# Two-layer conditioned transformer encoder with FFN, gMLP and attention sublayers

A Trainium2 kernel in Tile, and a series of changes to it. Each change is traced through the code, then its result is given.

The kernel runs six residual sublayers on two 128-row tiles, `X[0]` and `X[1]`, and streams weights through `rawp` into high and low halves in `unitp`. Each `gemm_pass` walks a list of weight units, accumulates three products per `k` slice in PSUM, and calls `tick` after each unit. `tick` advances a clock that runs deferred steps from `late`, prepares coming weights, and issues adaLN sums at the rate that `step` sets. Transposes, splits, modulation, attention scores and small loads are mostly placed by lags in this clock, with `flush` as a fallback when a tile is missing. Slots in the pools are reused under tracked dependencies, so an earlier tile's last reader must not wait, directly or through an engine's written order, on the later tile that needs its slot.

## The inputs

The reference program's inputs, by name, type and shape:

~~~text
x: float32 [1, 256, 1024]
c: float32 [1, 1024]
w_ada: float32 [2, 1024, 9216]
b_ada: float32 [2, 9216]
ln_g: float32 [2, 3, 1024]
ln_b: float32 [2, 3, 1024]
ffn_gu: float32 [2, 2, 1024, 5632]
ffn_down: float32 [2, 2, 2816, 1024]
gmlp_w_in: float32 [1, 1024, 4096]
gmlp_b_in: float32 [1, 4096]
gmlp_ln_g: float32 [1, 2048]
gmlp_ln_b: float32 [1, 2048]
gmlp_w_s: float32 [1, 8, 128, 128]
gmlp_b_s: float32 [1, 8, 128]
gmlp_w_out: float32 [1, 2048, 1024]
w_ada_kv: float32 [1024, 2048]
b_ada_kv: float32 [2048]
w_kv: float32 [1024, 2048]
attn_w_q: float32 [1, 1024, 1024]
attn_rel_bias: float32 [1, 16, 320]
attn_w_o: float32 [1, 1024, 1024]
~~~

## The kernel

This version passes the check below.

~~~python
from contextlib import ExitStack
import concourse.bass as bass
import concourse.tile as tile
from concourse import mybir
from concourse.masks import make_identity
from concourse._compat import with_exitstack
F32 = mybir.dt.float32
F32R = mybir.dt.float32r
AF = mybir.ActivationFunctionType
ALU = mybir.AluOpType
AX = mybir.AxisListType
P = 128
D = 1024
SEQ = 256
NT = SEQ // P
KD = D // P
D_FF = 2816
GH = 2048
NG = 8
NH = 16
HD = 64
CH = 64
NREL = 320
RELW = 384
ALPHA = 4.0 ** 0.25
EPS = 1e-5
NEG = -1.0e30
HALVES = (0, 512, 1024)
ENDS = [HALVES, (0, 512, 768, 1024)]
N_RAW = 6
N_UNIT = 11
N_BIG = 18
LAG_A = 3
LAG_H = (4.5, 5)
LAG_H2 = 2
LAG_R = ((18, 22), (18, 22))
LAG_S = 1
LAG_HL = 2
LAG_K = 8
LAG_W = 8
LAG_T = 1.5
LAG_V = ((5, 8, 28, 32), (5, 9, 30, 36))
AHEAD = 6
AHEAD_H = 8
LAG_G = 8
N_WARM = (6, 28)
COLS = [(0, 1), (0, 0), (0, 4), (0, 3), (0, 7), (0, 6), (1, 1), (1, 0), ("kv", 1), ("kv", 0),
        (1, 4), (1, 3), (1, 7), (1, 6)]
N_MODS = len(COLS)
COLS += [(l, m) for l in range(2) for m in (2, 5, 8)]
SUMS = [(0, 2), (0, 4), (0, 3), (0, 5), (0, 7), (0, 6), (0, 8), (1, 1), (1, 0), ("kv", 1), ("kv", 0),
        (1, 2), (1, 4), (1, 3), (1, 5), (1, 7), (1, 6), (1, 8)]
@with_exitstack
def encoder_kernel(ctx, tc, a, out):
    nc = tc.nc
    ET = mybir.EngineType
    PSUM = bass.MemoryType.PSUM
    pool = lambda name, bufs, **kw: ctx.enter_context(tc.tile_pool(name=name, bufs=bufs, **kw))
    const = pool("const", 1)
    rawp = pool("rawp", N_RAW)
    unitp = pool("unitp", N_UNIT)
    htp = pool("htp", 8)
    bigp = pool("bigp", N_BIG)
    xp = pool("xp", 1)
    rowp = pool("rowp", 1)
    gatep = pool("gatep", 2)
    dramp = pool("dramp", 2, space=bass.MemoryType.DRAM)
    sgp = pool("sgp", 5)
    ap_ = pool("ap", 4)
    bcp = pool("bcp", 2)
    smp = pool("smp", 4)
    modp = pool("modp", 6)
    ps = pool("ps", 6, space=PSUM)
    pt = pool("pt", 2, space=PSUM)
    uid = [0]
    def nm(s):
        uid[0] += 1
        return f"{s}_{uid[0]}"
    c_row = const.tile([P, D], F32, name="c_row")
    c_raw = const.tile([P, KD], F32, name="c_raw")
    nc.sync.dma_start(out=c_raw, in_=a["c"].rearrange("o (p j) -> (o p) j", j=KD))
    X = [xp.tile([P, D], F32, name=f"X{t}") for t in range(NT)]
    c_act = const.tile([P, KD], F32, name="c_act")
    bcol = const.tile([P, len(COLS), KD], F32, name="bcol")
    ident = const.tile([P, P], F32, name="ident")
    make_identity(nc, ident)
    nc.scalar.activation(c_act, c_raw, AF.Silu)
    mhalf = const.tile([P, 1], F32, name="mhalf")
    nc.vector.memset(mhalf, -0.5)
    lncols = const.tile([P, 2, 6, KD], F32, name="lncols")
    bs_sb = const.tile([P, NG], F32, name="bs_sb")
    wsT = const.tile([P, NG, P], F32, name="wsT")
    def load_first():
        nc.sync.dma_start(out=bcol, in_=a["b_cols"])
        for sl in (slice(0, N_MODS, 2), slice(N_MODS, None)):
            nc.gpsimd.tensor_scalar(bcol[:, sl], bcol[:, sl], 1.0, None, op0=ALU.add)
    def load_x(t):
        nc.sync.dma_start(out=X[t], in_=a["x"][t * P:(t + 1) * P, :])
    def load_small():
        nc.sync.dma_start(out=lncols, in_=a["lncols"])
        nc.sync.dma_start(out=bs_sb, in_=a["b_sT"])
        nc.sync.dma_start(out=wsT, in_=a["w_sT"])
        nc.gpsimd.memset(wsT[CH:P, :, 0:CH], 0.0)
    def load_raw(srcs, p=None, tag="raw"):
        raw = (p or rawp).tile([P, D], F32, tag=tag, name=nm("raw"))
        for view, src in srcs(raw):
            nc.sync.dma_start(out=view, in_=src)
        count["loads"] += 1
        return raw
    def load_col(ci, j):
        return load_raw(lambda raw: [(raw, a["w_cols"][ci, j * P:(j + 1) * P, :])])
    def column(ci, j, m, raw):
        nc.vector.tensor_tensor_reduce(out=raw, in0=raw, in1=c_row, scale=1.0,
                                       scalar=bcol[:, ci, j:j + 1], op0=ALU.mult, op1=ALU.add,
                                       accum_out=m[:, j:j + 1])
    mods = {}
    count = {"loads": 0}
    vec = {}
    def sum_step(key, j):
        ci = COLS.index(key)
        if j == 0:
            vec[key] = modp.tile([P, KD], F32, tag="mod", name=nm("mod"))
        column(ci, j, vec[key], load_col(ci, j))
        if j == KD - 1:
            if ci < N_MODS:
                mods[key] = vec[key]
            else:
                finish_gate(key, vec[key])
    gates = []
    def finish_gate(key, m):
        if key[1] != 5:
            nc.vector.tensor_scalar(m, m, 0.5, None, op0=ALU.mult)
        row = dramp.tile([1, D], F32, tag="grow", name=nm("grow"))
        nc.gpsimd.dma_start(out=row.rearrange("o (p j) -> (o p) j", j=KD), in_=m)
        def load():
            g = gatep.tile([P, D], F32, tag="gate", name=nm("gate"))
            nc.sync.dma_start(out=g, in_=row.partition_broadcast(P))
            mods[key] = g
        gates.append((count["loads"] + LAG_G, load))
    def load_gates(all_=False):
        while gates and (all_ or count["loads"] >= gates[0][0]):
            gates.pop(0)[1]()
    sums = [(key, j) for key in SUMS for j in range(KD)]
    ada = {"rate": [(0.0, 0.0)], "credit": 0.0}
    def pump(n, quiet):
        left, rate = ada["rate"][0]
        if not quiet:
            ada["credit"] = min(ada["credit"] + n * rate, 2.0)
        if len(ada["rate"]) > 1:
            ada["rate"][0] = (left - n, rate)
            if left - n <= 0:
                ada["rate"].pop(0)
    def run_sums(full):
        if sums and ada["credit"] >= (2.0 if full else 1.0):
            ada["credit"] -= 1.0
            sum_step(*sums.pop(0))
    def need(*keys):
        while any(k in [k_ for k_, _ in sums] for k in keys):
            sum_step(*sums.pop(0))
    stream = []
    part_ = {}
    ready = {}
    now = {"hi": 0, "lo": 0, "freed": 0, "ahead": 0, "first": 0, "n": 1, "ticks": 1.0, "at": 0.0,
           "next": 0}
    def prep_hi():
        n = now["hi"]
        raw = load_raw(stream[n])
        hi = unitp.tile([P, D], F32R, tag="hi", name=nm("hi"))
        nc.scalar.copy(hi, raw)
        part_[n] = raw, hi
        now["hi"] += 1
    def prep_lo():
        n = now["lo"]
        if n == now["hi"]:
            prep_hi()
        raw, hi = part_.pop(n)
        lo = unitp.tile([P, D], F32R, tag="lo", name=nm("lo"))
        nc.vector.tensor_tensor(lo, raw, hi.bitcast(F32), op=ALU.subtract)
        ready[n] = hi, lo
        now["lo"] += 1
    def prep(to, soon=0):
        free = min(now["freed"] + N_UNIT, len(stream))
        done_ = now["lo"]
        while now["lo"] < min(soon if now["lo"] > done_ else max(int(to), soon), free):
            prep_lo()
        while now["hi"] < min(now["lo"] + 1, free):
            prep_hi()
        return now["lo"] > done_
    def get(n):
        while now["lo"] <= n:
            prep_lo()
        return ready[n]
    def begin(n, ahead=AHEAD):
        now.update(ahead=ahead, first=now["next"], n=n, ticks=NT * n, at=0.0, next=now["next"] + n)
        return range(now["first"], now["next"])
    def row_units(w, k0, nk, c0=0):
        return [lambda raw, k=k: [(raw, w[k * P:(k + 1) * P, c0:c0 + D])]
                for k in range(k0, k0 + nk)]
    def gu_units(w, c0, wd):
        wv = w.rearrange("k (s f) -> k s f", s=2)
        if wd == 512:
            return [lambda raw, k=k: [(raw.rearrange("p (s n) -> p s n", s=2),
                                       wv[k * P:(k + 1) * P, :, c0:c0 + 512])] for k in range(KD)]
        def two(raw, k):
            rv = raw.rearrange("p (q s n) -> p q s n", q=2, s=2)
            return [(rv[:, q], wv[(k + q) * P:(k + q + 1) * P, :, c0:c0 + 256]) for q in range(2)]
        return [lambda raw, k=k: two(raw, k) for k in range(0, KD, 2)]
    def new_accs(nb):
        return [ps.tile([P, 512], F32, tag="ps", name=nm("acc")) for _ in range(nb)]
    def mm_unit(accs, xs, w, ui, nk, k0=0, ns=None, cuts=HALVES):
        wh, wl = w
        nb = len(accs)
        per = 2 if nb == 1 else 1
        for q in range(per):
            k = k0 + ui * per + q
            xh, xl = xs[k]
            cols = [(accs[s][:, :cuts[q + s + 1] - cuts[q + s]], slice(cuts[q + s], cuts[q + s + 1]))
                    for s in (range(nb) if ns is None else ns)]
            for acc, sl in cols:
                nc.tensor.matmul(acc, lhsT=xh, rhs=wh[:, sl], start=k == 0, stop=False)
                nc.tensor.matmul(acc, lhsT=xh, rhs=wl[:, sl], start=False, stop=False)
            for acc, sl in cols:
                nc.tensor.matmul(acc, lhsT=xl, rhs=wh[:, sl], start=False, stop=k == nk - 1)
    late = []
    def after(n, fn, early=False):
        late.append([n, fn, early])
    def flush():
        while late:
            late.pop(0)[1]()
    def tick(n, soon=0, quiet=False, split=True):
        for e in late:
            e[0] -= n
        due = [e for e in late if e[0] <= 0]
        for e in sorted(due, key=lambda e: not e[2]):
            late.remove(e)
            e[1]()
        now["at"] += n
        full = split and prep(now["first"] + now["ahead"] + now["n"] * now["at"] / now["ticks"], soon)
        pump(n, quiet)
        if not quiet:
            run_sums(full)
        load_gates()
    def gemm_pass(t, xs, units, nk, nb=2, accs=None, k0=0, cuts=HALVES, half=None):
        accs = accs or new_accs(nb)
        for ns in ([[s] for s in range(nb)] if half else [None]):
            share = (cuts[ns[0] + 1] - cuts[ns[0]]) / D if ns else 1
            for i, n in enumerate(units):
                mm_unit(accs, xs, get(n), i, nk, k0, ns, cuts)
                if t == NT - 1 and (not ns or ns[0] == nb - 1):
                    now["freed"] = n + 1
                tick(share, n + 3 if t == 0 else 0, half is not None,
                     half is None or t == 0 or (i % 2 == 1 and i < 6))
            if half:
                half(ns[0], accs[ns[0]])
        return accs
    def split4(src, tiles, then, lag=LAG_S):
        hi, lo = tiles
        nc.scalar.copy(hi, src)
        def second():
            nc.vector.tensor_tensor(lo, src, hi.bitcast(F32), op=ALU.subtract)
            then()
        after(lag, second, True)
    def tiles4(hi, lo, n):
        return [(hi[:, q * P:(q + 1) * P], lo[:, q * P:(q + 1) * P]) for q in range(n)]
    def transpose_split(src, n, p, tag, store):
        tp = pt.tile([P, 512], F32, tag="pt", name=nm("tp"))
        for q in range(n):
            nc.tensor.transpose(tp[:, q * P:(q + 1) * P], src[:, q * P:(q + 1) * P], ident)
        hi = p.tile([P, 512], F32R, tag=tag, name=nm("th"))
        lo = p.tile([P, 512], F32R, tag=tag, name=nm("tl"))
        split4(tp[:, :n * P], (hi[:, :n * P], lo[:, :n * P]),
               lambda: store.extend(tiles4(hi, lo, n)))
    def modulated(tp, A, B, js, p, tag, store, lag):
        w = len(js) * P
        hf = sgp.tile([P, 512], F32, tag="sg", name=nm("hf"))
        for i, j in enumerate(js):
            sl = slice(i * P, (i + 1) * P)
            nc.scalar.activation(hf[:, sl], tp[:, sl], AF.Identity,
                                 bias=B[:, j:j + 1], scale=A[:, j:j + 1])
        hi = p.tile([P, 512], F32R, tag=tag, name=nm("hh"))
        lo = p.tile([P, 512], F32R, tag=tag, name=nm("hl"))
        split4(hf[:, :w], (hi[:, :w], lo[:, :w]),
               lambda: store.extend(tiles4(hi, lo, len(js))), lag)
    def make_h(t, half, mods_):
        js = range(half * 4, half * 4 + 4)
        tp = pt.tile([P, 512], F32, tag="pt", name=nm("hp"))
        for i, j in enumerate(js):
            nc.tensor.transpose(tp[:, i * P:(i + 1) * P], X[t][:, j * P:(j + 1) * P], ident)
        (A, B, p, tag, store), *others = mods_
        modulated(tp, A, B, js, p, tag, store[t], LAG_HL)
        if others:
            xs = bigp.tile([P, 512], F32, tag="b", name=nm("xs"))
            nc.scalar.copy(xs, tp)
        for A, B, p, tag, store in others:
            after(LAG_K, lambda A=A, B=B, p=p, tag=tag, store=store:
                  modulated(xs, A, B, js, p, tag, store[t], LAG_S))
    def affine(scl, shift, ln):
        A = modp.tile([P, KD], F32, tag="A", name=nm("A"))
        B = modp.tile([P, KD], F32, tag="B", name=nm("B"))
        g, b = lncols[:, 0, ln, :], lncols[:, 1, ln, :]
        nc.vector.tensor_tensor(A, scl, g, op=ALU.mult)
        nc.vector.tensor_tensor(B, scl, b, op=ALU.mult)
        nc.vector.tensor_tensor(B, B, shift, op=ALU.add)
        return A, B
    def add_y(t, n, acc, gate, first, cuts):
        if gate not in mods:
            need(gate)
            load_gates(True)
        if waiting[t]:
            flush()
        sl = slice(cuts[n], cuts[n + 1])
        w = sl.stop - sl.start
        tmp = sgp.tile([P, w], F32, tag="sg", name=nm("gy"))
        nc.vector.tensor_tensor(tmp, acc[:, :w], mods[gate][:, sl], op=ALU.mult)
        if first:
            nc.vector.scalar_tensor_tensor(X[t][:, sl], X[t][:, sl], ALPHA, tmp,
                                           op0=ALU.mult, op1=ALU.add)
        else:
            nc.vector.tensor_tensor(X[t][:, sl], X[t][:, sl], tmp, op=ALU.add)
    def pieces(x_, cuts):
        return [x_[:, c0:c1] for c0, c1 in zip(cuts, cuts[1:])]
    class Stats:
        def __init__(self, n):
            self.n = 0
            self.st = smp.tile([P, n, 6], F32, tag=f"st{n}", name=nm("st"))
        def add(self, x_):
            nc.vector.bn_stats(out=self.st[:, self.n, :], in_=x_)
            self.n += 1
        def rstd(self):
            mv = smp.tile([P, 2], F32, tag="mv", name=nm("mv"))
            nc.vector.bn_aggr(out=mv, in_=self.st)
            rs = smp.tile([P, 2], F32, tag="rs", name=nm("rs"))
            nc.vector.tensor_scalar(rs[:, 0:1], mv[:, 1:2], EPS, None, op0=ALU.add)
            nc.gpsimd.tensor_tensor(rs[:, 1:2], rs[:, 0:1], mhalf, op=ALU.pow)
            return mv[:, 0:1], rs[:, 1:2]
    lnrow = {}
    def load_lnrow(ln):
        g = rowp.tile([P, D], F32, tag="lng", name=nm("lng"))
        b = rowp.tile([P, D], F32, tag="lnb", name=nm("lnb"))
        nc.sync.dma_start(out=g, in_=a["ln_g"][ln:ln + 1, :].partition_broadcast(P))
        nc.sync.dma_start(out=b, in_=a["ln_b"][ln:ln + 1, :].partition_broadcast(P))
        lnrow[ln] = (g, b)
    waiting = [[], []]
    def residual_affine(t, ln):
        def part(sl):
            g, b = lnrow[ln]
            nc.vector.tensor_tensor(X[t][:, sl], X[t][:, sl], g[:, sl], op=ALU.mult)
            nc.vector.tensor_tensor(X[t][:, sl], X[t][:, sl], b[:, sl], op=ALU.add)
            waiting[t].remove(sl)
        waiting[t] = [slice(i * 512, (i + 1) * 512) for i in range(2)]
        for lag, sl in zip(LAG_R[t], waiting[t]):
            after(lag, lambda sl=sl: part(sl))
    hT = [[], []]
    hkT = [[], []]
    def end_sublayer(t, stats, ln, nxt):
        mu, rs = stats.rstd()
        for x_ in pieces(X[t], HALVES):
            nc.vector.tensor_scalar(x_, x_, mu, rs, op0=ALU.subtract, op1=ALU.mult)
        hT[t] = []
        after(LAG_H[t], lambda: make_h(t, 0, nxt["mods"]))
        def second():
            make_h(t, 1, nxt["mods"])
            residual_affine(t, ln)
            if t == 0:
                after(LAG_W, lambda: load_lnrow(ln))
        after(LAG_H[t] + LAG_H2, second)
    def last_y(t, gate, first, done, cuts=HALVES):
        stats = Stats(len(cuts) - 1)
        def half(n, acc):
            add_y(t, n, acc, gate, first, cuts)
            stats.add(X[t][:, cuts[n]:cuts[n + 1]])
            if n == len(cuts) - 2:
                done(t, stats)
        return half
    def gu_out(t, accs, wd, aT, lag=LAG_A):
        g, u = accs if wd == 512 else (accs[0][:, :wd], accs[0][:, wd:])
        sg = sgp.tile([P, 512], F32, tag="sg", name=nm("sg"))
        nc.scalar.activation(sg[:, :wd], g, AF.Silu)
        def second():
            av = ap_.tile([P, 512], F32, tag="a", name=nm("a"))
            nc.vector.tensor_tensor(av[:, :wd], u, sg[:, :wd], op=ALU.mult)
            after(lag, lambda: transpose_split(av, wd // P, bigp, "b", aT[t]))
        after(LAG_S, second)
    def gu_part(part, aT):
        for c0, wd in part:
            units = begin(KD if wd == 512 else KD // 2)
            for t in range(NT):
                accs = gemm_pass(t, Later(hT, t), units, KD, nb=wd // 256)
                gu_out(t, accs, wd, aT)
    def first_gu_part(w_gu, part, aT):
        units = [gu_units(w_gu, c0, wd) for c0, wd in part]
        warm = pt.tile([P, 512], F32, tag="pt", name=nm("warm"))
        for i in range(N_WARM[0]):
            nc.tensor.transpose(warm[:, i % 4 * P:(i % 4 + 1) * P], ident, ident)
        for n, copy in enumerate((nc.scalar.copy, nc.vector.tensor_copy)):
            warm = pt.tile([P, 512], F32, tag="pt", name=nm("cps"))
            for q in range(4):
                cj = c_act[:, n * 4 + q:n * 4 + q + 1]
                nc.tensor.transpose(warm[:, q * P:(q + 1) * P], cj.to_broadcast([P, P]), ident)
            copy(c_row[:, n * 512:(n + 1) * 512], warm)
        warm = pt.tile([P, 512], F32, tag="pt", name=nm("warm"))
        for i in range(N_WARM[1]):
            nc.tensor.transpose(warm[:, i % 4 * P:(i % 4 + 1) * P], ident, ident)
        accs = [[new_accs(2) for _ in range(NT)], [new_accs(2)]]
        accs[1].append([pt.tile([P, 512], F32, tag="pt", name=nm("acc")) for _ in range(2)])
        sc, sh = (modp.tile([P, KD], F32, tag="mod", name=nm("mod")) for _ in range(2))
        xT = [rowp.tile([P, D], F32, tag=tag, name=nm("xT")) for tag in ("lng", "lnb")]
        cur = {}
        def tiles(k):
            if k % 2 == 0:
                cur["hf"] = sgp.tile([P, 512], F32, tag="sg", name=nm("hf"))
                cur["hi"] = htp.tile([P, 512], F32R, tag="h", name=nm("hh"))
                cur["lo"] = htp.tile([P, 512], F32R, tag="h", name=nm("hl"))
            sl = slice(k % 2 * SEQ, (k % 2 + 1) * SEQ)
            for t in range(NT):
                s_ = slice(sl.start + t * P, sl.start + (t + 1) * P)
                hT[t].append((cur["hi"][:, s_], cur["lo"][:, s_]))
            return cur["hf"][:, sl], (cur["hi"][:, sl], cur["lo"][:, sl])
        def matmuls(gi, k, w):
            wh, wl = w
            pairs = [(hT[t][k], acc, slice(n * 512, (n + 1) * 512))
                     for t in range(NT) for n, acc in enumerate(accs[gi][t])]
            for (xh, _), acc, sl in pairs:
                nc.tensor.matmul(acc, lhsT=xh, rhs=wh[:, sl], start=k == 0, stop=False)
            for (_, xl), acc, sl in pairs:
                nc.tensor.matmul(acc, lhsT=xl, rhs=wh[:, sl], start=False, stop=False)
            for (xh, _), acc, sl in pairs:
                nc.tensor.matmul(acc, lhsT=xh, rhs=wl[:, sl], start=False, stop=k == KD - 1)
        def halves(srcs):
            raw = load_raw(srcs)
            hi = unitp.tile([P, D], F32R, tag="hi", name=nm("hi"))
            lo = unitp.tile([P, D], F32R, tag="lo", name=nm("lo"))
            nc.scalar.copy(hi, raw)
            def second():
                nc.vector.tensor_tensor(lo, raw, hi.bitcast(F32), op=ALU.subtract)
                return hi, lo
            return second
        def load_x(k, n):
            part = slice(k % 4 * SEQ, (k % 4 + n) * SEQ)
            nc.sync.dma_start(out=xT[k // 4][:, part], in_=a["xT"][:, k // 4, part])
        def modulate(k):
            hf, (hi, lo) = tiles(k)
            nc.scalar.activation(hf, xT[k // 4][:, k % 4 * SEQ:(k % 4 + 1) * SEQ], AF.Identity,
                                 bias=sh[:, k:k + 1], scale=sc[:, k:k + 1])
            nc.scalar.copy(hi, hf)
            return hf, lambda: nc.vector.tensor_tensor(lo, hf, hi.bitcast(F32), op=ALU.subtract)
        raws = [load_col(ci, 0) for ci in range(2)]
        load_first()
        load_x(0, 1)
        raw = load_raw(units[0][0], gatep, "gate")
        for ci, m in enumerate((sc, sh)):
            column(ci, 0, m, raws[ci])
        hf, split_h = modulate(0)
        split_h()
        for t in range(NT):
            for n, acc in enumerate(accs[0][t]):
                nc.tensor.matmul(acc, lhsT=hf[:, t * P:(t + 1) * P], rhs=raw[:, n * 512:(n + 1) * 512],
                                 start=True, stop=False)
        second = halves(units[1][0])
        for k in range(1, KD):
            raws = [load_col(ci, k) for ci in range(2)]
            if k == 1 or k % 2 == 0:
                load_x(k, 1 if k == 1 else 2)
            matmuls(1, k - 1, second())
            first = halves(units[0][k])
            for ci, m in enumerate((sc, sh)):
                column(ci, k, m, raws[ci])
            hf, split_h = modulate(k)
            w = first()
            split_h()
            matmuls(0, k, w)
            second = halves(units[1][k])
        w = second()
        prep(1)
        for t in range(NT):
            gu_out(t, accs[0][t], 512, aT, 5 + t)
        matmuls(1, KD - 1, w)
        tick(2, 3)
        for t in range(NT):
            gu_out(t, accs[1][t], 512, aT, 5 + t)
    class Later:
        def __init__(self, store, t):
            self.store, self.t = store, t
        def __getitem__(self, k):
            if k >= len(self.store[self.t]):
                flush()
            return self.store[self.t][k]
    def down_chunks(nk):
        cut = [0, *range(nk % KD or KD, nk + 1, KD)]
        return list(zip(cut, cut[1:]))
    def down(nk, aT, gate, first, done=None, before_last=None, cuts=(HALVES, HALVES)):
        accs = [None] * NT
        for k0, k1 in down_chunks(nk):
            last = k1 == nk
            units = begin(k1 - k0, AHEAD_H if last and done else AHEAD)
            if last and before_last:
                before_last()
            for t in range(NT):
                half = last_y(t, gate, first, done, cuts[t]) if last and done else None
                accs[t] = gemm_pass(t, Later(aT, t), units, nk, len(cuts[t]) - 1, accs[t], k0,
                                    cuts[t], half)
                if last and not done:
                    for n in range(len(cuts[t]) - 1):
                        add_y(t, n, accs[t][n], gate, first, cuts[t])
    def ffn(l, i, gate, done, before_last, parts, start=None, cuts=(HALVES, HALVES)):
        for pi, part in enumerate(parts):
            aT = [[], []]
            if start and pi == 0:
                first_gu_part(a["ffn_gu"][l, i], part[:2], aT)
                start()
                gu_part(part[2:], aT)
            else:
                gu_part(part, aT)
            last = pi == len(parts) - 1
            down(sum(w for _, w in part) // P, aT, gate, pi == 0,
                 done if last else None, before_last if last else None,
                 cuts if last else (HALVES, HALVES))
    def ffn_stream(l, i, parts, skip=0):
        for pi, part in enumerate(parts):
            for c0, wd in part[skip if pi == 0 else 0:]:
                stream.extend(gu_units(a["ffn_gu"][l, i], c0, wd))
            stream.extend(row_units(a["ffn_down"][l, i], part[0][0] // P,
                                    sum(w for _, w in part) // P))
    PARTS1 = [[(c, 512) for c in (0, 512, 1024)], [(1536, 512), (2048, 512), (2560, 256)]]
    PARTS2 = [[(0, 512), (512, 512)], [(1024, 512), (1536, 256)], [(1792, 512), (2304, 512)]]
    def gmlp_stream():
        for c0 in (GH, GH + D):
            stream.extend(row_units(a["w_in"], 0, KD, c0))
        for ui in range(2):
            stream.extend(row_units(a["w_in"], 0, KD, ui * D))
            stream.extend(row_units(a["w_out"], ui * KD, KD))
    def gmlp(gate, done, before_last):
        V = [[bigp.tile([P, 512], F32, tag="b", name=nm("V")) for _ in range(4)] for _ in range(NT)]
        stats = [Stats(4) for _ in range(NT)]
        def bias_tiles(c0):
            bts = []
            for n in range(2):
                bt = bcp.tile([P, 512], F32, tag="bc", name=nm("bin"))
                nc.scalar.dma_start(
                    out=bt, in_=a["b_in"][:, c0 + n * 512:c0 + (n + 1) * 512].partition_broadcast(P))
                bts.append(bt)
            return bts
        vrow = []
        def load_vrow(n):
            gb = []
            for src in ("v_g", "v_b"):
                x_ = bigp.tile([P, 512], F32, tag="b", name=nm(src))
                nc.sync.dma_start(out=x_, in_=a[src][:, n * 512:(n + 1) * 512].partition_broadcast(P))
                gb.append(x_)
            vrow.append(gb)
        def v_norm(t):
            mu, rs = stats[t].rstd()
            def part(n):
                v, (g, b) = V[t][n], vrow[n]
                nc.vector.scalar_tensor_tensor(v, v, mu, g, op0=ALU.subtract, op1=ALU.mult)
                nc.vector.scalar_tensor_tensor(v, v, rs, b, op0=ALU.mult, op1=ALU.add)
            for n in range(4):
                after(LAG_V[t][n], lambda n=n: part(n))
        for vi in range(2):
            units = begin(KD)
            bts = bias_tiles(GH + vi * D)
            if vi == 1:
                for n in range(4):
                    after(4 if n < 2 else 32 + 2 * n, lambda n=n: load_vrow(n))
            for t in range(NT):
                accs = gemm_pass(t, Later(hT, t), units, KD)
                vs = V[t][vi * 2:vi * 2 + 2]
                for n, v in enumerate(vs):
                    nc.vector.tensor_tensor(v, accs[n], bts[n], op=ALU.add)
                    nc.scalar.activation(v, v, AF.Gelu)
                def second(t=t, vs=vs, vi=vi):
                    for v in vs:
                        stats[t].add(v)
                    if vi == 1:
                        v_norm(t)
                after(LAG_S, second)
        def spatial(t, us, ui, aT):
            sps = []
            for n in range(2):
                sp = pt.tile([P, 512], F32, tag="pt", name=nm("sp"))
                for q in range(2):
                    g = ui * 4 + n * 2 + q
                    sl = slice(q * 256, (q + 1) * 256)
                    nc.tensor.matmul(sp[:, sl], lhsT=wsT[:, g, :], rhs=V[t][ui * 2 + n][:, sl],
                                     start=True, stop=True)
                sps.append(sp)
            def second():
                for n, sp in enumerate(sps):
                    av = ap_.tile([P, 512], F32, tag="a", name=nm("us"))
                    for q in range(2):
                        g = ui * 4 + n * 2 + q
                        sl = slice(q * 256, (q + 1) * 256)
                        nc.vector.scalar_tensor_tensor(av[:, sl], sp[:, sl], bs_sb[:, g:g + 1],
                                                       us[n][:, sl], op0=ALU.add, op1=ALU.mult)
                    after(LAG_A - 1 + n,
                          lambda av=av: transpose_split(av, 4, bigp, "b", aT[t]))
            after(LAG_S, second)
        for ui in range(2):
            units = begin(KD)
            bts = bias_tiles(ui * D)
            aT = [[], []]
            for t in range(NT):
                accs = gemm_pass(t, Later(hT, t), units, KD)
                us = []
                for n in range(2):
                    u = sgp.tile([P, 512], F32, tag="sg", name=nm("u"))
                    nc.vector.tensor_tensor(u, accs[n], bts[n], op=ALU.add)
                    nc.scalar.activation(u, u, AF.Gelu)
                    us.append(u)
                after(LAG_S, lambda t=t, us=us, ui=ui, aT=aT: spatial(t, us, ui, aT))
            down(KD, aT, gate, ui == 0, done if ui == 1 else None,
                 before_last if ui == 1 else None)
    def transposed(accs, scale, name, store):
        def turn(n, s_):
            tp = pt.tile([P, 512], F32, tag="pt", name=nm("tp"))
            for q in range(4):
                nc.tensor.transpose(tp[:, q * P:(q + 1) * P], s_[:, q * P:(q + 1) * P], ident)
            store(n, tp)
        for n in range(2):
            s_ = sgp.tile([P, 512], F32, tag="sg", name=nm(name))
            nc.scalar.mul(s_, accs[n], scale)
            after(LAG_T + n, lambda n=n, s_=s_: turn(n, s_))
    def attention_stream():
        for w, c0 in ((a["w_kv"], 0), (a["w_q"], 0), (a["w_kv"], D), (a["w_o"], 0)):
            stream.extend(row_units(w, 0, KD, c0))
    def attention(gate, done, before_last):
        groups = [[tuple(range(b + p, b + 8, 2)) for b in (0, 8) for p in (0, 1)],
                  [tuple(range(b + p, b + 4, 2)) for b in (0, 4, 8, 12) for p in (0, 1)]]
        order = [(t, hs) for t in range(NT) for hs in groups[t]]
        bias = {}
        def load_bias():
            if len(bias) == len(order):
                return
            t, hs = order[len(bias)]
            nk = P * (t + 1)
            bt = bcp.tile([P, len(hs), nk], F32, tag="bc", name=nm("bias"))
            src = bass.AP(a["rel"].tensor, hs[0] * P * RELW + 2 * P - t * P,
                          [[RELW - 1, P], [2 * P * RELW, len(hs)], [1, nk]])
            nc.scalar.dma_start(out=bt, in_=src)
            nc.gpsimd.memset(bt[0:CH, :, nk - CH:nk], NEG)
            bias[t, hs] = bt
        for _ in range(2):
            load_bias()
        kT = [bigp.tile([P, 2, SEQ], F32, tag="b", name=nm("kT")) for _ in range(4)]
        vv = [None] * NT
        qT = [None] * NT
        units = begin(KD)
        for t in range(NT):
            accs = gemm_pass(t, Later(hkT, t), units, KD)
            def store_k(n, tp, t=t):
                for m in range(2):
                    nc.scalar.copy(kT[n * 2 + m][:, :, t * P:(t + 1) * P],
                                   tp.rearrange("p (q s) -> p q s", q=4)[:, m * 2:m * 2 + 2, :])
            transposed(accs, 1.0, "k", store_k)
        units = begin(KD)
        for t in range(NT):
            accs = gemm_pass(t, Later(hT, t), units, KD)
            qT[t] = [bigp.tile([P, 512], F32, tag="b", name=nm("qT")) for _ in range(2)]
            transposed(accs, HD ** -0.5, "q", lambda n, tp, t=t: nc.scalar.copy(qT[t][n], tp))
        st = {}
        oT = [[], []]
        ob = {}
        def scores(t, hs):
            nk = P * (t + 1)
            nh = len(hs)
            bt = bias[t, hs]
            sc = ps.tile([P, 512], F32, tag="ps", name=nm("sc"))
            pr = sgp.tile([P, nh, nk], F32, tag="sg", name=nm("pr"))
            m = smp.tile([P, 4, nh], F32, tag="m", name=nm("m"))
            for q, h in enumerate(hs):
                b0 = (h % 2) * HD
                hp = h // 2
                nc.tensor.matmul(sc[:, q * nk:(q + 1) * nk],
                                 lhsT=qT[t][hp // 4][b0:b0 + HD, (hp % 4) * P:(hp % 4 + 1) * P],
                                 rhs=kT[hp // 2][b0:b0 + HD, hp % 2, 0:nk], start=True, stop=True)
            for q in range(nh):
                nc.vector.tensor_tensor_reduce(out=pr[:, q, :], in0=sc[:, q * nk:(q + 1) * nk],
                                               in1=bt[:, q, :], scale=1.0, scalar=-3.0e38,
                                               op0=ALU.add, op1=ALU.max, accum_out=m[:, 0, q:q + 1])
            nc.vector.tensor_scalar(m[:, 1, :], m[:, 0, :], -1.0, None, op0=ALU.mult)
            for q in range(nh):
                nc.scalar.activation(pr[:, q, :], pr[:, q, :], AF.Exp, bias=m[:, 1, q:q + 1],
                                     scale=1.0, accum_out=m[:, 2, q:q + 1])
            load_bias()
            def second():
                nc.vector.reciprocal(m[:, 3, :], m[:, 2, :])
                for q in range(nh):
                    nc.vector.tensor_scalar(pr[:, q, :], pr[:, q, :], m[:, 3, q:q + 1], None,
                                            op0=ALU.mult)
                st[(t, hs)] = pr
            after(LAG_T, second)
        def probsT(t, hs):
            pr = st[(t, hs)]
            tp = pt.tile([P, 512], F32, tag="pt", name=nm("pT"))
            nb = t + 1
            for q in range(len(hs)):
                for b in range(nb):
                    i = q * nb + b
                    nc.tensor.transpose(tp[:, i * P:(i + 1) * P], pr[:, q, b * P:(b + 1) * P], ident)
            pT = ap_.tile([P, 512], F32, tag="a", name=nm("pTs"))
            nc.scalar.copy(pT, tp)
            st[(t, hs)] = pT
        def v_proj(t, units):
            accs = gemm_pass(t, Later(hkT, t), units, KD)
            vv[t] = []
            for n in range(2):
                v = bigp.tile([P, 512], F32, tag="b", name=nm("vv"))
                nc.scalar.copy(v, accs[n])
                vv[t].append(v)
        def av(t, hs):
            pT = st.pop((t, hs))
            nb = t + 1
            if hs[0] % 8 == 0:
                ob[t] = ps.tile([P, 512], F32, tag="ps", name=nm("ob"))
            o = ob[t]
            for q, h in enumerate(hs):
                r0 = (h % 2) * HD
                c0 = ((h % 8) // 2) * P
                for b in range(nb):
                    i = q * nb + b
                    nc.tensor.matmul(o[r0:r0 + HD, c0:c0 + P],
                                     lhsT=vv[b][h // 8][:, (h % 8) * HD:(h % 8 + 1) * HD],
                                     rhs=pT[:, i * P:(i + 1) * P], start=b == 0, stop=b == nb - 1)
            if hs[-1] % 8 == 7:
                hi = bigp.tile([P, 512], F32R, tag="b", name=nm("oh"))
                lo = bigp.tile([P, 512], F32R, tag="b", name=nm("ol"))
                split4(o, (hi, lo), lambda: oT[t].extend(tiles4(hi, lo, 4)))
        def later(*steps):
            for lag, f, t, gs in steps:
                for g in gs:
                    after(lag, lambda f=f, t=t, g=g: f(t, g))
        units = begin(KD)
        g0, g1 = groups
        later(*((i + 3, scores, 0, g0[i:i + 1]) for i in range(4)))
        v_proj(0, units)
        for i in range(4):
            later((i + 0.5, probsT, 0, g0[i:i + 1]), (i + 0.5, scores, 1, g1[i:i + 1]))
        later((5, av, 0, g0[:2]), (6, av, 0, g0[2:]))
        v_proj(1, units)
        for i in range(2):
            probsT(1, g1[i])
            scores(1, g1[i + 4])
        before_last()
        for i in (2, 3):
            later((i - 1, probsT, 1, g1[i:i + 1]), (i - 1, scores, 1, g1[i + 4:i + 5]))
        later((3, av, 1, g1[:2]), (4, av, 1, g1[2:4]), (5, probsT, 1, g1[4:6]),
              (6, av, 1, g1[4:6]), (6.5, probsT, 1, g1[6:]), (7, av, 1, g1[6:]))
        units = begin(KD, AHEAD_H)
        for t in range(NT):
            gemm_pass(t, Later(oT, t), units, KD, half=last_y(t, gate, True, done))
    def next_affine(ln, nxt, *keys):
        def f():
            need(*(k for ks in keys for k in ks))
            nxt["mods"] = [affine(mods[s_], mods[b_], ln) + dst
                           for (s_, b_), dst in zip(keys, ((htp, "h", hT), (bigp, "b", hkT)))]
        return f
    def step(ln, *rate):
        ada["rate"] = list(rate)
        nxt = {}
        return lambda t, stats: end_sublayer(t, stats, ln, nxt), nxt
    def final(t, stats):
        mu, rs = stats.rstd()
        g, b = lnrow[5]
        for c0, c1 in zip(ENDS[t], ENDS[t][1:]):
            x_ = X[t][:, c0:c1]
            nc.vector.scalar_tensor_tensor(x_, x_, mu, g[:, c0:c1], op0=ALU.subtract, op1=ALU.mult)
            nc.vector.scalar_tensor_tensor(x_, x_, rs, b[:, c0:c1], op0=ALU.mult, op1=ALU.add)
            nc.sync.dma_start(out=out[t * P:(t + 1) * P, c0:c1], in_=x_)
    def start():
        for lag, fn in ((12, lambda: load_x(0)), (18, lambda: load_x(1)), (40, load_small)):
            after(lag, fn)
    ffn_stream(0, 0, PARTS1, 2)
    gmlp_stream()
    ffn_stream(0, 1, PARTS1)
    ffn_stream(1, 0, PARTS2)
    attention_stream()
    ffn_stream(1, 1, PARTS1)
    with tc.manual_schedule(engines={ET.SP, ET.PE, ET.DVE, ET.Activation, ET.Pool}):
        done, nxt = step(0, (6, 0), (16, 0.55), (0, 0.55))
        ffn(0, 0, (0, 2), done, next_affine(0, nxt, ((0, 4), (0, 3))), PARTS1, start=start)
        done, nxt = step(1, (24, 0), (8, 0.3), (20, 0), (0, 0.25))
        gmlp((0, 5), done, next_affine(1, nxt, ((0, 7), (0, 6))))
        done, nxt = step(2, (18, 0), (0, 0.42))
        ffn(0, 1, (0, 8), done, next_affine(2, nxt, ((1, 1), (1, 0)), (("kv", 1), ("kv", 0))), PARTS1)
        done, nxt = step(3, (22, 0), (0, 0.33))
        ffn(1, 0, (1, 2), done, next_affine(3, nxt, ((1, 4), (1, 3))), PARTS2)
        done, nxt = step(4, (12, 0), (0, 0.47))
        attention((1, 5), done, next_affine(4, nxt, ((1, 7), (1, 6))))
        step(5, (18, 0), (0, 0.3))
        ffn(1, 1, (1, 8), final, lambda: load_lnrow(5), PARTS1, cuts=ENDS)
def kernel(x, c, w_ada, b_ada, ln_g, ln_b, ffn_gu, ffn_down, gmlp_w_in, gmlp_b_in, gmlp_ln_g,
           gmlp_ln_b, gmlp_w_s, gmlp_b_s, gmlp_w_out, w_ada_kv, b_ada_kv, w_kv, attn_w_q,
           attn_rel_bias, attn_w_o):
    import numpy as np
    import concourse.bacc as bacc
    from concourse.bass_utils import run_bass_kernel_spmd
    n = lambda v: np.asarray(v)
    cols = lambda v: n(v).reshape(6, KD, P).transpose(2, 0, 1)
    rel = np.zeros((NH, P, RELW), np.float32)
    rel[:, :, :NREL] = n(attn_rel_bias)[0][:, None, ::-1]
    w_of = lambda l, m: (n(w_ada_kv) if l == "kv" else n(w_ada)[l])[:, m * D:(m + 1) * D]
    b_of = lambda l, m: (n(b_ada_kv).reshape(-1) if l == "kv" else n(b_ada)[l])[m * D:(m + 1) * D]
    feat = lambda i: np.arange(D) if i < N_MODS else np.arange(D).reshape(P, KD).T.reshape(-1)
    by_p = np.arange(D).reshape(P, KD).T.reshape(-1)
    arrays = {
        "x": n(x)[0], "c": n(c).reshape(1, D),
        "xT": n(x)[0].T.reshape(2, KD // 2, P, SEQ).transpose(2, 0, 1, 3).reshape(P, 2, D),
        "w_cols": np.stack([w_of(*k)[by_p].T[feat(i)] for i, k in enumerate(COLS)]),
        "b_cols": np.stack([b_of(*k)[feat(i)].reshape(KD, P) for i, k in enumerate(COLS)])
                  .transpose(2, 0, 1),
        "ln_g": n(ln_g).reshape(6, D), "ln_b": n(ln_b).reshape(6, D),
        "lncols": np.stack([cols(ln_g), cols(ln_b)], axis=1),
        "ffn_gu": n(ffn_gu), "ffn_down": n(ffn_down),
        "w_in": n(gmlp_w_in)[0], "b_in": n(gmlp_b_in), "v_g": n(gmlp_ln_g), "v_b": n(gmlp_ln_b),
        "w_sT": n(gmlp_w_s)[0].transpose(2, 0, 1), "b_sT": n(gmlp_b_s)[0].T,
        "w_out": n(gmlp_w_out)[0],
        "w_kv": n(w_kv), "w_q": n(attn_w_q)[0], "rel": rel, "w_o": n(attn_w_o)[0],
    }
    arrays = {k: np.ascontiguousarray(v) for k, v in arrays.items()}
    nc = bacc.Bacc("TRN2", target_bir_lowering=False, num_devices=1, dynamic_dma_scratch_size=1024)
    aps = {k: nc.dram_tensor(k, v.shape, mybir.dt.from_np(v.dtype), kind="ExternalInput").ap()
           for k, v in arrays.items()}
    out = nc.dram_tensor("out", (SEQ, D), F32, kind="ExternalOutput").ap()
    with tile.TileContext(nc) as tc:
        encoder_kernel(tc, aps, out)
    r = run_bass_kernel_spmd(nc, [arrays], core_ids=[0])
    return r.results[0]["out"].reshape(1, SEQ, D)
~~~

## The check

Each version is built for the chip and then run in the instruction-level simulator with its race detector on. The run must end, and the outputs must be finite and agree with the reference within bounds. A version can fail by a data race (a PSUM bank conflict among them), a semaphore race, a deadlock, NaN or inf, wrong values, a read of memory that it has not written, or a refusal by the build. The simulator fills memory that was never written with NaN and refuses most reads of bytes that still belong to an earlier tile. Tile gives a tile its slot at its first write; tiles of one tag take their slots in the order in which the code first writes them, while other ready work may be reordered; a deadlock over slots is found when the kernel is built.

## Change 1, to the kernel above

~~~diff
--- before.py
+++ after.py
@@ -96,8 +96,9 @@
             nc.gpsimd.tensor_scalar(bcol[:, sl], bcol[:, sl], 1.0, None, op0=ALU.add)
     def load_x(t):
         nc.sync.dma_start(out=X[t], in_=a["x"][t * P:(t + 1) * P, :])
+    def load_lncols():
+        nc.sync.dma_start(out=lncols, in_=a["lncols"])
     def load_small():
-        nc.sync.dma_start(out=lncols, in_=a["lncols"])
         nc.sync.dma_start(out=bs_sb, in_=a["b_sT"])
         nc.sync.dma_start(out=wsT, in_=a["w_sT"])
         nc.gpsimd.memset(wsT[CH:P, :, 0:CH], 0.0)
@@ -767,7 +768,7 @@
             nc.vector.scalar_tensor_tensor(x_, x_, rs, b[:, c0:c1], op0=ALU.mult, op1=ALU.add)
             nc.sync.dma_start(out=out[t * P:(t + 1) * P, c0:c1], in_=x_)
     def start():
-        for lag, fn in ((12, lambda: load_x(0)), (18, lambda: load_x(1)), (40, load_small)):
+        for lag, fn in ((12, lambda: load_x(0)), (18, lambda: load_x(1)), (40, load_lncols), (104, load_small)):
             after(lag, fn)
     ffn_stream(0, 0, PARTS1, 2)
     gmlp_stream()
@@ -776,13 +777,13 @@
     attention_stream()
     ffn_stream(1, 1, PARTS1)
     with tc.manual_schedule(engines={ET.SP, ET.PE, ET.DVE, ET.Activation, ET.Pool}):
-        done, nxt = step(0, (6, 0), (16, 0.55), (0, 0.55))
+        done, nxt = step(0, (6, 0), (16, 0.55), (96, 0.43), (0, 0))
         ffn(0, 0, (0, 2), done, next_affine(0, nxt, ((0, 4), (0, 3))), PARTS1, start=start)
-        done, nxt = step(1, (24, 0), (8, 0.3), (20, 0), (0, 0.25))
+        done, nxt = step(1, (22, 0), (10, 0.4), (20, 0), (0, 0.31))
         gmlp((0, 5), done, next_affine(1, nxt, ((0, 7), (0, 6))))
         done, nxt = step(2, (18, 0), (0, 0.42))
         ffn(0, 1, (0, 8), done, next_affine(2, nxt, ((1, 1), (1, 0)), (("kv", 1), ("kv", 0))), PARTS1)
-        done, nxt = step(3, (22, 0), (0, 0.33))
+        done, nxt = step(3, (20, 0), (0, 0.36))
         ffn(1, 0, (1, 2), done, next_affine(3, nxt, ((1, 4), (1, 3))), PARTS2)
         done, nxt = step(4, (12, 0), (0, 0.47))
         attention((1, 5), done, next_affine(4, nxt, ((1, 7), (1, 6))))
~~~

The change moves the `lncols` load into its own `load_lncols` at lag 40, delays `load_small` to lag 104, and alters the `step` rates at which adaLN sums are issued. Two things are to be checked: whether `load_small` is issued before `spatial` first reads `wsT` and `bs_sb`, and whether each `modp` and `gatep` slot is free in time under the new rates.

`start()` runs after `first_gu_part`. From there `ffn` takes 16 + 24 + 40 + 20 = 100 ticks, the two `vi` passes take 32, and tile 0 of the first `ui` pass takes 8. With `LAG_S` the first `spatial` runs at tick 141, and its `second()`, which reads `bs_sb`, at 142. `load_small` is issued at 104, before both. `load_lncols` is issued at 40, before the first `affine` at 84.

Credit accrues only on non-quiet ticks: 36.32 in the first sublayer, then 12.68, 41.16, 34.56 and 16.92. `need` with the 2.0 cap bounds the count by 50 after gMLP, then 91 and 125. Before `next_affine(2, ...)` the unread vectors are (1, 1), (1, 0), both "kv" ones and (1, 2), five of six `modp` slots; other sublayers hold at most three.

Gate (0, 8) ends at sum 56, past 50, so it follows (0, 2)'s last `add_y`. Gates (1, 2) and (1, 5) end at 96 and 120, past 91, after the uses of (0, 5) and (0, 8). Gate (1, 8) ends at 144, past 125, after (1, 2). Two `gatep` slots suffice.

Verdict: it passes the check.

Result: the version passed the check.

## Change 2, to the kernel above

~~~diff
--- before.py
+++ after.py
@@ -737,12 +737,9 @@
             later((i + 0.5, probsT, 0, g0[i:i + 1]), (i + 0.5, scores, 1, g1[i:i + 1]))
         later((5, av, 0, g0[:2]), (6, av, 0, g0[2:]))
         v_proj(1, units)
-        for i in range(2):
-            probsT(1, g1[i])
-            scores(1, g1[i + 4])
         before_last()
-        for i in (2, 3):
-            later((i - 1, probsT, 1, g1[i:i + 1]), (i - 1, scores, 1, g1[i + 4:i + 5]))
+        for i in range(4):
+            later((0.7 * i, probsT, 1, g1[i:i + 1]), (0.7 * i, scores, 1, g1[i + 4:i + 5]))
         later((3, av, 1, g1[:2]), (4, av, 1, g1[2:4]), (5, probsT, 1, g1[4:6]),
               (6, av, 1, g1[4:6]), (6.5, probsT, 1, g1[6:]), (7, av, 1, g1[6:]))
         units = begin(KD, AHEAD_H)
@@ -776,9 +773,9 @@
     attention_stream()
     ffn_stream(1, 1, PARTS1)
     with tc.manual_schedule(engines={ET.SP, ET.PE, ET.DVE, ET.Activation, ET.Pool}):
-        done, nxt = step(0, (6, 0), (16, 0.55), (0, 0.55))
+        done, nxt = step(0, (6, 0), (16, 0.55), (96, 0.43), (0, 0))
         ffn(0, 0, (0, 2), done, next_affine(0, nxt, ((0, 4), (0, 3))), PARTS1, start=start)
-        done, nxt = step(1, (24, 0), (8, 0.3), (20, 0), (0, 0.25))
+        done, nxt = step(1, (22, 0), (10, 0.4), (20, 0), (0, 0.28))
         gmlp((0, 5), done, next_affine(1, nxt, ((0, 7), (0, 6))))
         done, nxt = step(2, (18, 0), (0, 0.42))
         ffn(0, 1, (0, 8), done, next_affine(2, nxt, ((1, 1), (1, 0)), (("kv", 1), ("kv", 0))), PARTS1)
~~~

The change defers four `probsT`/`scores` pairs of tile 1 into the output-projection pass at lags of 0.7 * i, after `before_last()`, and alters two `step` rates. Two things are to be checked: whether every `probsT` and `av` finds its `st` entry in the expected form, and whether live `pr`, `pT`, `sc` and `ob` tiles fit the slots of `sgp`, `ap_` and `ps`.

In `v_proj(1)`, `scores` of `g1[0]` to `g1[3]` run at ticks 1 to 4, and each `second()` stores `pr` in `st` by ticks 3 to 6. The output pass ticks by 0.5, so the four new pairs run at 0.5, 1.0, 1.5 and 2.5. Each `probsT` there replaces `pr` by `pT`, and `av` pops those at 3 and 4. The new `scores` finish `second()` at 2.0, 2.5, 3.0 and 4.0; their `probsT` calls come at 5 and 6.5, and `av` at 6 and 7. Every entry has the expected form.

Four `pr` tiles enter the pass. In each pair `probsT` stands before `scores` in `late`, so four stay live; `tmp` of `add_y` after tick 4 is the fifth, and `sgp` has five slots. Four `pT` are live at 2.5, two leave at 3 and two at 4, and later pairs hold two, within four `ap_` slots; tile 0's `pT` were popped in `v_proj(1)`. In `ps`, two accumulators stand beside one `sc` or one `ob`, three of six slots.

The new rates give 36.32 credits in the first sublayer and 11.84 in gMLP. With `need` and the 2.0 cap the count of sums is at most 50 after gMLP, then 91 and 122. Gates (0, 8), (1, 2), (1, 5) and (1, 8) end at sums 56, 96, 120 and 144, so each follows the last `add_y` on its `gatep` slot's earlier gate, and at most five vectors wait in the six `modp` slots.

Verdict: it passes the check.

Result: the version passed the check.

## Change 3, on top of change 2

~~~diff
--- before.py
+++ after.py
@@ -96,8 +96,9 @@
             nc.gpsimd.tensor_scalar(bcol[:, sl], bcol[:, sl], 1.0, None, op0=ALU.add)
     def load_x(t):
         nc.sync.dma_start(out=X[t], in_=a["x"][t * P:(t + 1) * P, :])
+    def load_lncols():
+        nc.sync.dma_start(out=lncols, in_=a["lncols"])
     def load_small():
-        nc.sync.dma_start(out=lncols, in_=a["lncols"])
         nc.sync.dma_start(out=bs_sb, in_=a["b_sT"])
         nc.sync.dma_start(out=wsT, in_=a["w_sT"])
         nc.gpsimd.memset(wsT[CH:P, :, 0:CH], 0.0)
@@ -652,11 +653,6 @@
                     nc.scalar.copy(kT[n * 2 + m][:, :, t * P:(t + 1) * P],
                                    tp.rearrange("p (q s) -> p q s", q=4)[:, m * 2:m * 2 + 2, :])
             transposed(accs, 1.0, "k", store_k)
-        units = begin(KD)
-        for t in range(NT):
-            accs = gemm_pass(t, Later(hT, t), units, KD)
-            qT[t] = [bigp.tile([P, 512], F32, tag="b", name=nm("qT")) for _ in range(2)]
-            transposed(accs, HD ** -0.5, "q", lambda n, tp, t=t: nc.scalar.copy(qT[t][n], tp))
         st = {}
         oT = [[], []]
         ob = {}
@@ -729,19 +725,28 @@
             for lag, f, t, gs in steps:
                 for g in gs:
                     after(lag, lambda f=f, t=t, g=g: f(t, g))
+        g0, g1 = groups
+        def each(f, t, gs, *lags):
+            later(*((lag, f, t, [g]) for lag, g in zip(lags, gs)))
         units = begin(KD)
-        g0, g1 = groups
-        later(*((i + 3, scores, 0, g0[i:i + 1]) for i in range(4)))
+        for t in range(NT):
+            if t == 1:
+                each(scores, 0, g0, 4, 5.5, 7)
+            accs = gemm_pass(t, Later(hT, t), units, KD)
+            qT[t] = [bigp.tile([P, 512], F32, tag="b", name=nm("qT")) for _ in range(2)]
+            transposed(accs, HD ** -0.5, "q", lambda n, tp, t=t: nc.scalar.copy(qT[t][n], tp))
+        units = begin(KD)
+        each(probsT, 0, g0, 1, 2.5, 3.5, 5)
+        each(scores, 0, g0[3:], 1.7)
+        each(scores, 1, g1, 4, 5, 6, 7)
         v_proj(0, units)
-        for i in range(4):
-            later((i + 0.5, probsT, 0, g0[i:i + 1]), (i + 0.5, scores, 1, g1[i:i + 1]))
-        later((5, av, 0, g0[:2]), (6, av, 0, g0[2:]))
+        each(av, 0, g0, 1, 1, 2, 2)
+        each(probsT, 1, g1, 2.5, 3.5, 5, 6.5)
+        each(scores, 1, g1[4:], 3, 4.5, 6, 7.5)
         v_proj(1, units)
         before_last()
-        for i in range(4):
-            later((0.7 * i, probsT, 1, g1[i:i + 1]), (0.7 * i, scores, 1, g1[i + 4:i + 5]))
-        later((3, av, 1, g1[:2]), (4, av, 1, g1[2:4]), (5, probsT, 1, g1[4:6]),
-              (6, av, 1, g1[4:6]), (6.5, probsT, 1, g1[6:]), (7, av, 1, g1[6:]))
+        each(av, 1, g1, 1, 1, 2, 2, 4, 4, 6, 6)
+        each(probsT, 1, g1[4:], 2.5, 3, 4.5, 5)
         units = begin(KD, AHEAD_H)
         for t in range(NT):
             gemm_pass(t, Later(oT, t), units, KD, half=last_y(t, gate, True, done))
@@ -764,7 +769,7 @@
             nc.vector.scalar_tensor_tensor(x_, x_, rs, b[:, c0:c1], op0=ALU.mult, op1=ALU.add)
             nc.sync.dma_start(out=out[t * P:(t + 1) * P, c0:c1], in_=x_)
     def start():
-        for lag, fn in ((12, lambda: load_x(0)), (18, lambda: load_x(1)), (40, load_small)):
+        for lag, fn in ((12, lambda: load_x(0)), (18, lambda: load_x(1)), (40, load_lncols), (150, load_small)):
             after(lag, fn)
     ffn_stream(0, 0, PARTS1, 2)
     gmlp_stream()
~~~

The change respreads attention's `scores`, `probsT` and `av` calls over the query, value and output passes, loads `lncols` separately at lag 40, and moves `load_small` to lag 150. Two things are to be checked: whether the `pr` and `s_` tiles live together fit the five `sgp` slots, and whether `wsT` and `bs_sb` are loaded before `spatial` reads them.

In the query pass of tile 1, `scores` of `g0[0]`, `g0[1]` and `g0[2]` run at ticks 4, 6 and 7, after tile 0's `s_` tiles were read at 2 and 3. Three `pr` plus the two `s_` of tile 1 make five, which is `pool("sgp", 5)`. In `v_proj(0)` a `probsT` at tick 1 and a `turn` at tick 2 each free a slot before `g0[3]` takes one, and no more than four stay live afterwards. The slots suffice.

`start()` now queues `load_small` at 150. After it, the first `ffn` takes 16 + 24 + 40 + 20 = 100 ticks, the two `vi` passes take 32, and tile 0 of the first `ui` pass takes 8. `after(LAG_S, ...)` then runs `spatial` at tick 141. No `flush` pulls the load forward: `waiting[t]` is empty at every `add_y` of the first FFN, and the `aT` and `hT` tiles are stored before the passes ask for them.

So the matmul with `lhsT=wsT[:, g, :]` is issued nine ticks before the DMA into `wsT`. It reads unwritten memory; `bs_sb`, read at tick 142, is equally unwritten but comes later.

Verdict: it reads memory that it has not written, or goes out of bounds.

Result: the version read memory that it had not written, or went out of bounds.

~~~text
RuntimeError: Attempt to read data for sbuf tensor wsT_119 (id: 16) accessed memory that's uninitialized
~~~

## Change 4, on top of change 2

~~~diff
--- before.py
+++ after.py
@@ -96,8 +96,9 @@
             nc.gpsimd.tensor_scalar(bcol[:, sl], bcol[:, sl], 1.0, None, op0=ALU.add)
     def load_x(t):
         nc.sync.dma_start(out=X[t], in_=a["x"][t * P:(t + 1) * P, :])
+    def load_lncols():
+        nc.sync.dma_start(out=lncols, in_=a["lncols"])
     def load_small():
-        nc.sync.dma_start(out=lncols, in_=a["lncols"])
         nc.sync.dma_start(out=bs_sb, in_=a["b_sT"])
         nc.sync.dma_start(out=wsT, in_=a["w_sT"])
         nc.gpsimd.memset(wsT[CH:P, :, 0:CH], 0.0)
@@ -652,11 +653,6 @@
                     nc.scalar.copy(kT[n * 2 + m][:, :, t * P:(t + 1) * P],
                                    tp.rearrange("p (q s) -> p q s", q=4)[:, m * 2:m * 2 + 2, :])
             transposed(accs, 1.0, "k", store_k)
-        units = begin(KD)
-        for t in range(NT):
-            accs = gemm_pass(t, Later(hT, t), units, KD)
-            qT[t] = [bigp.tile([P, 512], F32, tag="b", name=nm("qT")) for _ in range(2)]
-            transposed(accs, HD ** -0.5, "q", lambda n, tp, t=t: nc.scalar.copy(qT[t][n], tp))
         st = {}
         oT = [[], []]
         ob = {}
@@ -729,19 +725,28 @@
             for lag, f, t, gs in steps:
                 for g in gs:
                     after(lag, lambda f=f, t=t, g=g: f(t, g))
+        g0, g1 = groups
+        def each(f, t, gs, *lags):
+            later(*((lag, f, t, [g]) for lag, g in zip(lags, gs)))
         units = begin(KD)
-        g0, g1 = groups
-        later(*((i + 3, scores, 0, g0[i:i + 1]) for i in range(4)))
+        for t in range(NT):
+            if t == 1:
+                each(scores, 0, g0, 4, 5.5, 7)
+            accs = gemm_pass(t, Later(hT, t), units, KD)
+            qT[t] = [bigp.tile([P, 512], F32, tag="b", name=nm("qT")) for _ in range(2)]
+            transposed(accs, HD ** -0.5, "q", lambda n, tp, t=t: nc.scalar.copy(qT[t][n], tp))
+        units = begin(KD)
+        each(probsT, 0, g0, 1, 2.5, 3.5, 5)
+        each(scores, 0, g0[3:], 1.7)
+        each(scores, 1, g1, 4, 5, 6, 7)
         v_proj(0, units)
-        for i in range(4):
-            later((i + 0.5, probsT, 0, g0[i:i + 1]), (i + 0.5, scores, 1, g1[i:i + 1]))
-        later((5, av, 0, g0[:2]), (6, av, 0, g0[2:]))
+        each(av, 0, g0, 1, 1, 2, 2)
+        each(probsT, 1, g1, 2.5, 3.5, 5, 6.5)
+        each(scores, 1, g1[4:], 3, 4.5, 6, 7.5)
         v_proj(1, units)
         before_last()
-        for i in range(4):
-            later((0.7 * i, probsT, 1, g1[i:i + 1]), (0.7 * i, scores, 1, g1[i + 4:i + 5]))
-        later((3, av, 1, g1[:2]), (4, av, 1, g1[2:4]), (5, probsT, 1, g1[4:6]),
-              (6, av, 1, g1[4:6]), (6.5, probsT, 1, g1[6:]), (7, av, 1, g1[6:]))
+        each(av, 1, g1, 1, 1, 2, 2, 4, 4, 6, 6)
+        each(probsT, 1, g1[4:], 2.5, 3, 4.5, 5)
         units = begin(KD, AHEAD_H)
         for t in range(NT):
             gemm_pass(t, Later(oT, t), units, KD, half=last_y(t, gate, True, done))
@@ -764,7 +769,7 @@
             nc.vector.scalar_tensor_tensor(x_, x_, rs, b[:, c0:c1], op0=ALU.mult, op1=ALU.add)
             nc.sync.dma_start(out=out[t * P:(t + 1) * P, c0:c1], in_=x_)
     def start():
-        for lag, fn in ((12, lambda: load_x(0)), (18, lambda: load_x(1)), (40, load_small)):
+        for lag, fn in ((12, lambda: load_x(0)), (18, lambda: load_x(1)), (40, load_lncols), (104, load_small)):
             after(lag, fn)
     ffn_stream(0, 0, PARTS1, 2)
     gmlp_stream()
~~~

The change respreads attention's `scores`, `probsT` and `av` calls over the query, value and output passes, loads `lncols` separately at lag 40, and moves `load_small` to lag 104. Two things are to be checked: whether `wsT` and `bs_sb` are loaded before `spatial` reads them, and whether the `pr` and `s_` tiles live together fit the five `sgp` slots.

`load_small` is queued by `start()` with lag 104. Counting from there, the first `ffn` takes 16 + 24 ticks for its first part and 40 + 20 for its second, the two `vi` passes take 32, and tile 0 of the first `ui` pass takes 8. That is 140, and `after(LAG_S, ...)` puts the first `spatial` at 141 and the read of `bs_sb` at 142. The loads of `wsT` and `bs_sb` are issued at 104, in the first `vi` pass. `load_lncols` at 40 precedes `affine` at 84.

For `sgp`, `scores` of `g0[0:3]` write three `pr` at ticks 4, 6 and 7 of the query pass for tile 1; the two `s_` tiles follow, five in all. In `v_proj(0)`, `probsT` at tick 1 and `turn` at ticks 2 and 3 release slots, and `g0[3]` at tick 2 makes four live. `scores` of `g1[0:4]` at 4 to 7 bring four; in `v_proj(1)`, `probsT` at 3, 4, 5 and 7 keep the count within four. `tmp` at output tick 4 stands beside two `pr`. Five slots hold them. In `ap_`, `av` pops tile 0's four `pT` at ticks 1 and 2 of `v_proj(1)`, before tile 1's four are written from tick 3, and those leave at output ticks 1 and 2, before the next at 2.5. Each `st` entry is ready in time; the closest is `g0[3]`, stored at tick 4 of `v_proj(0)` and transposed at 5.

Verdict: it passes the check.

Result: the version passed the check.

## Change 5, on top of change 2

~~~diff
--- before.py
+++ after.py
@@ -379,7 +379,7 @@
         def second():
             av = ap_.tile([P, 512], F32, tag="a", name=nm("a"))
             nc.vector.tensor_tensor(av[:, :wd], u, sg[:, :wd], op=ALU.mult)
-            after(lag, lambda: transpose_split(av, wd // P, bigp, "b", aT[t]))
+            after(LAG_A, lambda: transpose_split(av, wd // P, bigp, "b", aT[t]))
         after(LAG_S, second)
     def gu_part(part, aT):
         for c0, wd in part:
@@ -473,7 +473,7 @@
         w = second()
         prep(1)
         for t in range(NT):
-            gu_out(t, accs[0][t], 512, aT, 5 + t)
+            gu_out(t, accs[0][t], 512, aT)
         matmuls(1, KD - 1, w)
         tick(2, 3)
         for t in range(NT):
~~~

The change makes `gu_out` always delay its transposes by `LAG_A`, so its `lag` argument goes unused, and drops that argument from the first calls in `first_gu_part`. Two things are to be checked: whether `transpose_split` obtains `pt` slots still needed by `accs[1][1]` only after their last read, and whether `aT[t]` receives its `hi`/`lo` tiles in column order.

`accs[1]` of tile 1 occupies both `pt` slots. The seconds of `accs[0]` run in `tick(2, 3)` and queue their transposes with `LAG_A` = 3. The two `gu_out` calls on `accs[1]` then read `g` in `Silu` at once and queue `second` with `LAG_S` = 1. At tick 1 of the next pass both of these read `u`, which is the last read of `accs[1][1]`. The first two `tp` tiles are written at tick 3, after it.

Those two `tp` tiles are read again by the subtracts of `split4`, due at tick 4. The transposes of `accs[1]` are due at tick 4 as well, but `split4` passes `True` for `early`, and `sorted` puts the subtracts first. Both slots are therefore free for them.

The same subtracts call `store.extend`. `aT[t]` gets columns 0 to 511 at tick 4 and 512 to 1023 at tick 5. The chunk at 1024 ends at ticks 8 and 16 and extends at 13 and 21, so each list is in column order.

Verdict: it passes the check.

Result: the version passed the check.

## Change 6, to the kernel above

~~~diff
--- before.py
+++ after.py
@@ -473,11 +473,11 @@
         w = second()
         prep(1)
         for t in range(NT):
-            gu_out(t, accs[0][t], 512, aT, 5 + t)
+            gu_out(t, accs[0][t], 512, aT)
         matmuls(1, KD - 1, w)
         tick(2, 3)
         for t in range(NT):
-            gu_out(t, accs[1][t], 512, aT, 5 + t)
+            gu_out(t, accs[1][t], 512, aT)
     class Later:
         def __init__(self, store, t):
             self.store, self.t = store, t
~~~

The change drops the `5 + t` lag from both sets of `gu_out` calls in `first_gu_part`, so their transposes follow at the default `LAG_A`. Two things are to be checked: whether `aT[t]` is extended by `accs[0][t]` before `accs[1][t]`, and whether the `pt` slots held by `accs[1][1]` and successive `tp` tiles are released ahead of each later transpose.

The `second` of each `accs[0][t]` runs inside `tick(2, 3)` and queues `transpose_split` with `LAG_A` = 3. The `second` of each `accs[1][t]` runs one tick into `gu_part` and queues its own with the same lag. The transposes therefore fall at ticks 3 and 4, and `split4` calls `store.extend` one tick later, at 4 and 5. Each `aT[t]` receives four tiles from `accs[0][t]` and then four from `accs[1][t]`; the chunk at 1024 follows at ticks 13 and 21.

`pt` has two slots, both held by `accs[1][1]`. `Silu` reads one tile when `gu_out` is called, and the multiply by `sg` reads the other at tick 1. The two `tp` tiles of `accs[0]` take the slots at tick 3. At tick 4 their subtracts and the transposes of `accs[1]` are due together; the subtracts carry `early=True` and `sorted` runs them first, so the old `tp` tiles have had their last read. The second pair is read at tick 5, well before the next transposes at tick 12. Every later transpose has a released slot.

Verdict: it passes the check.

Result: the version passed the check.

## Change 7, on top of change 4

~~~diff
--- before.py
+++ after.py
@@ -780,11 +780,11 @@
     with tc.manual_schedule(engines={ET.SP, ET.PE, ET.DVE, ET.Activation, ET.Pool}):
         done, nxt = step(0, (6, 0), (16, 0.55), (96, 0.43), (0, 0))
         ffn(0, 0, (0, 2), done, next_affine(0, nxt, ((0, 4), (0, 3))), PARTS1, start=start)
-        done, nxt = step(1, (22, 0), (10, 0.4), (20, 0), (0, 0.28))
+        done, nxt = step(1, (22, 0), (10, 0.4), (20, 0), (0, 0.31))
         gmlp((0, 5), done, next_affine(1, nxt, ((0, 7), (0, 6))))
         done, nxt = step(2, (18, 0), (0, 0.42))
         ffn(0, 1, (0, 8), done, next_affine(2, nxt, ((1, 1), (1, 0)), (("kv", 1), ("kv", 0))), PARTS1)
-        done, nxt = step(3, (22, 0), (0, 0.33))
+        done, nxt = step(3, (20, 0), (0, 0.36))
         ffn(1, 0, (1, 2), done, next_affine(3, nxt, ((1, 4), (1, 3))), PARTS2)
         done, nxt = step(4, (12, 0), (0, 0.47))
         attention((1, 5), done, next_affine(4, nxt, ((1, 7), (1, 6))))
~~~

The change raises the final sum rate in the gMLP `step` from 0.28 to 0.31 and, in the next layer's first FFN `step`, starts sums at 20 ticks with rate 0.36. Two things are to be checked: whether each reused `modp` slot's earlier vector has been read by `affine` or `finish_gate`, and whether each `gatep` load follows the last `add_y` on its slot's earlier gate.

`pump` adds credit only on non-quiet ticks. The first FFN adds 8.8 + 27.52, and gMLP adds 10 * 0.4 + 28 * 0.31 = 12.68, a total of 49.0. `need` in `next_affine(1, ...)` forces 48 sums, and leftover credit is at most 2.0, so 50 bounds the count. The second FFN adds 98 * 0.42 = 41.16, bound 91; the third adds 96 * 0.36 = 34.56, bound 125; attention adds 16.92, bound 142.

Each vector takes eight sums. Up to 91, `finish_gate` has read (0, 8) and `next_affine(0, ...)` and `next_affine(1, ...)` everything before it except gates already read, so (1, 1), (1, 0), two "kv" vectors and (1, 2) are unread: five of six `modp` slots. In every other sublayer at most three wait for `affine`.

`gatep` has two slots, so a load needs the gate two places earlier to be finished. (0, 8) completes at sum 56, above 50, after the first FFN. (1, 2) and (1, 5) complete at 96 and 120, above 91, so after the last `add_y` with (0, 5) and (0, 8). (1, 8) completes at 144, above 125, after the last one with (1, 2).

Verdict: it passes the check.

Result: the version passed the check.
